# A change to a kernel

A Trainium2 kernel in Tile. Each change is traced through the code before it is run; then its result is given, and at the end why.

## The inputs

From the reference program:

~~~python
D_MODEL = 1024
BATCH = 1
SEQ = 256
DEPTH = 2
N_MIXERS = 2
HEAD_DIM = 64
FOX_HEADS = D_MODEL // HEAD_DIM
DIL_HEADS = D_MODEL // HEAD_DIM
DIL_CONFIGS = ((128, 1), (512, 4), (2048, 16))
N_DIL_GROUPS = len(DIL_CONFIGS)
ROPE_THETA = 500000.0
ROPE_DIM = HEAD_DIM // 4
D_FF = 2816
Q_BLOCK = 128
EPS = 1e-6
MACARON_WEIGHT = 0.5
N_SUBLAYERS = 3
N_FOX_LAYERS = (DEPTH + 1) // 2
N_DIL_LAYERS = DEPTH // 2
FOX_IN = 3 * FOX_HEADS * HEAD_DIM + FOX_HEADS
DIL_IN = N_DIL_GROUPS * 3 * DIL_HEADS * HEAD_DIM
kernel_name = "hybrid_fox_dilated_macaron_adaln"
_drawn_inputs = setup_inputs
def setup_inputs(seed: int = 0) -> dict:
    key = jax.random.key(seed)
    ks = jax.random.split(key, 20)
    D = D_MODEL
    nrm = jax.random.normal
    x = nrm(ks[0], (BATCH, SEQ, D), jnp.float32)
    c = nrm(ks[1], (BATCH, D), jnp.float32)
    offs = jax.random.randint(ks[2], (BATCH, 1), 0, 4096, dtype=jnp.int32)
    positions = (offs + jnp.arange(SEQ, dtype=jnp.int32)[None, :]).astype(jnp.int32)
    mod_w = nrm(ks[3], (DEPTH, D, N_SUBLAYERS * 3 * D), jnp.float32) * (0.5 * D ** -0.5)
    mod_b = nrm(ks[4], (DEPTH, N_SUBLAYERS * 3 * D), jnp.float32) * 0.01
    norm_g = 1.0 + 0.02 * nrm(ks[5], (DEPTH, N_SUBLAYERS, D), jnp.float32)
    ffn_w_gate = nrm(ks[6], (DEPTH, 2, D, D_FF), jnp.float32) * D ** -0.5
    ffn_w_up = nrm(ks[7], (DEPTH, 2, D, D_FF), jnp.float32) * D ** -0.5
    ffn_w_down = nrm(ks[8], (DEPTH, 2, D_FF, D), jnp.float32) * D_FF ** -0.5
    fox_w_in = nrm(ks[9], (N_FOX_LAYERS, D, FOX_IN), jnp.float32) * D ** -0.5
    fox_b_f = jax.random.uniform(ks[10], (N_FOX_LAYERS, FOX_HEADS), jnp.float32, 1.0, 6.0)
    fox_q_g = 1.0 + 0.02 * nrm(ks[11], (N_FOX_LAYERS, HEAD_DIM), jnp.float32)
    fox_k_g = 1.0 + 0.02 * nrm(ks[12], (N_FOX_LAYERS, HEAD_DIM), jnp.float32)
    fox_w_out = nrm(ks[13], (N_FOX_LAYERS, FOX_HEADS * HEAD_DIM, D), jnp.float32) * (FOX_HEADS * HEAD_DIM) ** -0.5
    dil_w_in = nrm(ks[14], (N_DIL_LAYERS, D, DIL_IN), jnp.float32) * D ** -0.5
    dil_q_g = 1.0 + 0.02 * nrm(ks[15], (N_DIL_LAYERS, N_DIL_GROUPS, HEAD_DIM), jnp.float32)
    dil_k_g = 1.0 + 0.02 * nrm(ks[16], (N_DIL_LAYERS, N_DIL_GROUPS, HEAD_DIM), jnp.float32)
    dil_w_out = nrm(ks[17], (N_DIL_LAYERS, DIL_HEADS * HEAD_DIM, D), jnp.float32) * (DIL_HEADS * HEAD_DIM) ** -0.5
    return {"x": x, "c": c, "positions": positions, "mod_w": mod_w, "mod_b": mod_b,
            "norm_g": norm_g, "ffn_w_gate": ffn_w_gate, "ffn_w_up": ffn_w_up,
            "ffn_w_down": ffn_w_down, "fox_w_in": fox_w_in, "fox_b_f": fox_b_f,
            "fox_q_g": fox_q_g, "fox_k_g": fox_k_g, "fox_w_out": fox_w_out,
            "dil_w_in": dil_w_in, "dil_q_g": dil_q_g, "dil_k_g": dil_k_g, "dil_w_out": dil_w_out}
def setup_inputs(seed=0):
    import zlib
    import numpy as np
    out = dict(_drawn_inputs(seed))
    spreads = {}
    factors = {'mod_b': 5.295,
     'norm_g': 8.0,
     'fox_q_g': 8.0,
     'fox_k_g': 8.0,
     'dil_q_g': 8.0,
     'dil_k_g': 8.0}
    for name, (base, spread) in spreads.items():
        noise = np.random.default_rng([zlib.crc32(name.encode()), seed]).standard_normal(out[name].shape)
        drawn = base * np.exp(spread * noise) if base else spread * noise
        out[name] = __import__('jax').numpy.asarray(drawn.astype(out[name].dtype))
    for name, factor in factors.items():
        out[name] = (out[name] * factor).astype(out[name].dtype)
    return out
~~~

## The kernel

This version passes the check below. Parts that the changes do not touch are left out, as marked.

~~~python
import heapq
from collections import deque
from contextlib import ExitStack
import concourse.bass as bass
import concourse.tile as tile
from concourse import mybir
from concourse._compat import with_exitstack
F32 = mybir.dt.float32
F32R = mybir.dt.float32r
I32 = mybir.dt.int32
BF16 = mybir.dt.bfloat16
AF = mybir.ActivationFunctionType
OP = mybir.AluOpType
AX = mybir.AxisListType
P = 128
D = 1024
S = 256
NT = S // P
KT = D // P
DFF = 2816
NF = DFF // P
H = 16
HD = 64
HG = 4
ROPE = 8
lo8, hi8 = slice(0, ROPE), slice(ROPE, 2 * ROPE)
# ... lines 27 to 32 left out
OPEN_ACCS = 2
LO_BUFS = 2
T_FOX = 3
T_DIL = 3
PV_FOX = 2
PV_DIL = 2
FOX_FIRST = (18, 7, 7, 9)
FOX_PV = (0, 0, 14, 0)
# ... lines 41 to 51 stand in the diff
MOD_DELAY = 4
ACT_DELAY = 3
NORM_FOX = 5
NORM_DIL = 9
RAWS = 4
AHEAD = 6
MAN = 0
RI_DELAY = 1
# ... lines 60 to 67 left out
HEAD_GAP = 2
# ... lines 69 to 74 left out
NG = H // HG
CUM = P
GW = HG * HD
DIL = ((128, 1), (512, 4), (2048, 16))
ND = len(DIL)
EPS = 1e-6
# ... lines 81 to 89 left out
def trunk_kernel(ctx, tc, x_in, c_in, positions, mod_w, mod_b, norm_g, w_gate, w_up, w_down,
# ... lines 91 to 93 left out
    const = ctx.enter_context(tc.tile_pool(name="const", bufs=1))
    main = ctx.enter_context(tc.tile_pool(name="main", bufs=1))
    rawp = ctx.enter_context(tc.tile_pool(name="raw", bufs=1))
    wp = ctx.enter_context(tc.tile_pool(name="wp", bufs=WBUFS))
    dp = ctx.enter_context(tc.tile_pool(name="dp", bufs=1, space=bass.MemoryType.DRAM))
    ps = ctx.enter_context(tc.tile_pool(name="ps", bufs=1, space=bass.MemoryType.PSUM))
    engines = mybir.EngineType
    ctx.enter_context(tc.manual_schedule(engines={engines.PE, engines.SP}))
    def in_order(on=True):
        return tc.manual_schedule(engines={engines.DVE, engines.Activation, engines.Pool}) if on else ExitStack()
# ... lines 104 to 113 left out
    class Timed:
        def __init__(self, key, engine, cost):
            self.key, self.engine, self.cost = key, engine, cost
# ... lines 117 to 130 left out
    def bank():
        return ps.tile([P, 512], F32, tag="bank", bufs=8, name="bank")
    def block_bank():
        return ps.tile([P, 2, S], F32, tag="bank", bufs=8, name="block_bank")
    def bank4():
        return ps.tile([P, 4, P], F32, tag="bank", bufs=8, name="bank4")
    now = [0]
    events = []
    def at(delay, fn, mod=False):
        heapq.heappush(events, (now[0] + delay, seq(), fn, mod))
# ... lines 141 to 169 left out
        x.append(main.tile([P, D], F32, tag=f"x{t}", name=f"x{t}"))
# ... lines 171 to 176 left out
    class Weights:
        def __init__(self):
            self.plan, self.raws, self.parts, self.stamps = [], [], [], []
            self.loaded = self.hi = self.lo = self.used = self.live = 0
            self.started = False
# ... lines 182 to 184 left out
                raw = rawp.tile([P] + shape, F32, tag="raw", bufs=RAWS, name="raw")
# ... lines 186 to 195 left out
            wh = wp.tile([P] + shape, F32R, tag="wh", name="wh")
# ... lines 197 to 227 left out
    mods = {}
    class Mods:
        def __init__(self, order):
            self.steps = [(v, k) for v in order for k in range(KT)]
            self.loaded, self.done, self.open = 0, 0, 0
            self.raws, self.biases, self.dst = deque(), deque(), {}
# ... lines 234 to 245 left out
        def load(self):
            if self.loaded < len(self.steps):
                (l, s, j), k = self.steps[self.loaded]
                col = (s * 3 + j) * D
                raw = rawp.tile([P, D], F32, tag="mraw", bufs=2, name="mraw")
                nc.sync.dma_start(raw, mod_w[l, k * P:(k + 1) * P, col:col + D])
                self.raws.append(raw)
                self.loaded += 1
        def run(self):
            v, k = self.steps[self.done]
            l, s, j = v
            if k == 0:
                assert not self.open
                self.open += 1
                self.acc = main.tile([P, D], F32, tag="acc", bufs=1, name="acc")
            acc, raw = self.acc, self.raws.popleft()
            dve.scalar_tensor_tensor(acc, raw, ccol[:, k:k + 1], self.bias_tile if k == 0 else acc,
                                           op0=OP.mult, op1=OP.add)
            self.done += 1
            self.load()
            if k == 0:
                self.bias(self.done - 1 + KT)
            elif k == 2:
                dst = main.tile([P, D], F32, tag=f"mod{j}", name=f"mod{j}")
                if j == 1:
                    nc.sync.dma_start(dst, dram(norm_g, (l * 3 + s) * D, [[0, P], [1, D]]))
                mods[v] = dst
            elif k == KT - 1:
                self.finish(v, acc)
        def finish(self, v, acc):
            def hi():
                if weights.live >= WBUFS:
                    return at(1, hi)
                ah = wp.tile([P, D], F32R, tag="wh", name="wh")
                al = wp.tile([P, D], F32R, tag="wl", name="wl")
                weights.live += 1
                act.copy(ah, acc)
                at(1, lambda: lo(ah, al))
            def lo(ah, al):
                dve.tensor_sub(al, acc, ah.bitcast(F32))
                for h in range(2):
                    sl = slice(h * 512, (h + 1) * 512)
                    at(MOD_DELAY, lambda sl=sl, h=h: spread(sl, ah[:, sl], al[:, sl], h))
            def spread(sl, ah, al, h):
                dst = mods[v]
                bp = bank()
                pe.matmul(bp, ones, ah, start=True, stop=False)
                pe.matmul(bp, ones, al, start=False, stop=True)
                if v[2] == 1:
                    dve.scalar_tensor_tensor(dst[:, sl], bp, 1.0, dst[:, sl], op0=OP.add, op1=OP.mult)
                elif v[2] == 2 and v[1] != 1:
                    act.activation(dst[:, sl], bp, AF.Copy, scale=0.5)
                else:
                    act.copy(dst[:, sl], bp)
# ... lines 300 to 302 left out
            at(1, hi)
    class Pump:
        def __init__(self, vectors, units):
            self.n, self.units, self.done, self.seen = len(vectors) * KT, units, 0, 0
# ... lines 307 to 309 left out
        def go(self, want, force=False):
            if self.done < want and now[0] >= quiet[1] and (
                    force or self.done < want - BEHIND or not late("dve")):
                if vectors.open and vectors.steps[vectors.done][1] == 0:
                    return
                vectors.run()
                self.done += 1
        def flush(self):
            while self.done < self.n or vectors.open:
# ... lines 319 to 321 left out
    def mm_blocks(o, k, wh, wl, first, last):
        for i in range(4):
            blk, out_i = slice(i * P, (i + 1) * P), o[i // 2][:, i % 2]
            pe.matmul(out_i, wh[:, blk], hTh[:, :, k, :], start=first and i % 2 == 0, stop=False)
            pe.matmul(out_i, wh[:, blk], hTl[:, :, k, :], start=False, stop=False)
            pe.matmul(out_i, wl[:, blk], hTh[:, :, k, :], start=False, stop=last and i % 2 == 1)
    def mm3(o, ah, al, wh, wl, first, last):
# ... lines 329 to 371 stand in the diff
                                               op0=OP.mult, op1=OP.add)
        def turn(self, h, low=True):
            if self.last:
                return
            t, tp, ks = self.t, bank4(), slice(h * 4, (h + 1) * 4)
            for k in range(4):
                pe.transpose(tp[:, k, :], self.u[h][:, k * P:(k + 1) * P], ident)
            act.copy(hTh[:, t, ks, :], tp)
            self.low = lambda: dve.tensor_sub(hTl[:, t, ks, :], tp, hTh[:, t, ks, :].bitcast(F32))
            if low:
                self.low()
    def two_tiles(n, n_first, products, pump):
        ready = []
        def run(i, t):
            products(i, ready[i], t)
# ... lines 387 to 390 left out
        for i in range(n):
            ready.append(weights.need())
            pump()
            run(i, 0)
            if i == n_first - 1:
                for q in range(n_first):
                    both(q)
            elif i >= n_first:
                both(i)
    def plan_out(n_k, src):
# ... lines 401 to 423 stand in the diff
        last_units(0, 0)
        b0.gated(0)
        b0.add(0)
        b0.gain(0)
        last_units(0, 1)
        quiet[0] = now[0] + QUIET0
        b0.gated(1)
        b0.add(1)
        b0.gain(1)
# ... lines 433 to 452 stand in the diff
        at(TURN1 + 1, lambda: b1.turn(1))
    def plan_ffn(l, i, opened):
        wg, wu = w_gate[l, i], w_up[l, i]
        def rows(src, u, c0, n):
            return src[2 * u * P:(2 * u + 2) * P, c0:c0 + n].rearrange("(k p) n -> p k n", p=P)
        def tail():
            for u in range(KT // 2):
# ... lines 460 to 470 left out
    def ffn(l, i, s, pool, n_first, new_mods, permute=False, opening=None):
# ... lines 472 to 474 left out
        def lead():
            o = [bank() for _ in range(NT)]
            def products(u, w, t):
                for kk in range(2):
                    k = 2 * u + kk
                    mm3(o[t], hTh[:, t, k, :], hTl[:, t, k, :], w[0][:, kk, :], w[1][:, kk, :], k == 0, k == KT - 1)
            two_tiles(KT // 2, n_first, products, pump)
            return o
        def proj():
            o = [block_bank() for _ in range(2)]
# ... lines 485 to 497 left out
        def evacuate(dh, dl, src):
            act.copy(dh, src)
# ... lines 500 to 504 left out
        def combine_lead(t, sg, up):
            dve.tensor_mul(sg[:, 0:256], sg[:, 0:256], up)
            def turn():
                tp = bank4()
                for b in range(2):
                    pe.transpose(tp[:, b, :], sg[:, b * P:(b + 1) * P], ident)
                ks = slice(NF - 2, NF)
                if permute:
                    half = P // NT
                    src = tp[:, 0:2, :].rearrange("p b (j r) -> p r b j", r=NT)
                    dh, dl = (a[:, :, ks, t * half:(t + 1) * half] for a in (aTh, aTl))
                else:
                    src = tp[:, 0:2, :]
                    dh, dl = (a[:, t, ks, :] for a in (aTh, aTl))
                evacuate(dh, dl, src)
            at(ACT_DELAY + t, turn)
# ... lines 521 to 539 left out
    def open_trunk(wg, wu, pool):
# ... lines 541 to 549 left out
        nc.sync.dma_start(gb8[KT:3 * KT], mod_b[0, 0:2 * D].rearrange("(k p) -> k p", p=P))
        act.activation(c8, c8, AF.Silu)
        def columns(rows, n, cols):
            cps = bank()
# ... lines 554 to 556 left out
        xT = pool.tile([P, NT, KT, P], F32, name="xT")
        outs = [[block_bank() for _ in range(2)] for _ in range(3)]
        groups, k0 = [], 0
        for n in OPEN_GROUPS:
            groups.append((k0, n))
            k0 += n
        raws, ws = {}, {}
        uses = {}
# ... lines 565 to 571 stand in the diff
                dve.tensor_scalar(xn, x[t][:, h * 512:(h + 1) * 512], rs, None, op0=OP.mult)
                tp = bank4()
                for k in range(4):
                    pe.transpose(tp[:, k, :], xn[:, k * P:(k + 1) * P], ident)
                act.copy(xT[:, t, h * 4:(h + 1) * 4, :], tp)
            return [lambda: half(0), lambda: half(1)]
        def load_mod(q, rows):
            k0, n = groups[q]
            for k in range(rows.start, rows.stop, 2):
                raw = pool.tile([P, 2, 2, 2 * P], F32, tag="oraw", bufs=8, name="oraw")
                for i in range(2):
                    one = raw[:, i, :, 0:n * P]
                    nc.sync.dma_start(one, dram(mod_w, (k + i) * P * 9 * D + k0 * P, [[9 * D, P], [D, 2], [1, n * P]]))
                    raws[q, k + i] = one
        def load_weights(q):
            k0, n = groups[q]
            for k in range(k0, k0 + n):
                rows = slice(k * P, (k + 1) * P)
                raw = rawp.tile([P, 2, 512], F32, tag="raw", bufs=RAWS, name="raw")
# ... lines 591 to 594 left out
                    raw = rawp.tile([P, 2, 512], F32, tag="raw", bufs=RAWS, name="raw")
                    nc.sync.dma_start(raw, wg[k * P:(k + 2) * P, 512:1024].rearrange("(k p) n -> p k n", p=P))
                    ws[1, k] = raw
        def split(key):
            raw = ws[key]
            wh = wp.tile([P, 2, 512], F32R, tag="wh", name="wh")
            wl = wp.tile([P, 2, 512], F32R, tag="wl", name="wl")
            act.copy(wh, raw)
# ... lines 603 to 607 left out
        def reduce(q, rows, extra=()):
            n = groups[q][1]
            for k in rows:
# ... lines 611 to 613 left out
                else:
                    dve.scalar_tensor_tensor(accs[q, k % OPEN_ACCS], raws[q, k], ccol[:, k:k + 1], accs[q, k % OPEN_ACCS],
                                                   op0=OP.mult, op1=OP.add)
                if extra:
                    extra.pop(0)()
        def modulate(q, between, meanwhile):
            k0, n = groups[q]
            cp = bank()
# ... lines 622 to 629 left out
            ks = slice(k0, k0 + n)
            sb = pool.tile([P, 2, 2], F32, tag="sb", bufs=4, name="sb")
            dve.scalar_tensor_tensor(sb[:, 1, 0:n], cp[:, n:2 * n], 1.0, scale_b[:, ks], op0=OP.add, op1=OP.add)
            dve.tensor_mul(sb[:, 1, 0:n], sb[:, 1, 0:n], g00[:, ks])
            dve.tensor_add(sb[:, 0, 0:n], cp[:, 0:n], shift_b[:, ks])
            hk = pool.tile([P, NT, 2, P], F32, tag="hk", bufs=2, name="hk")
            for i in range(n):
                dve.tensor_scalar(hk[:, :, i, :], xT[:, :, k0 + i], sb[:, 1, i:i + 1], sb[:, 0, i:i + 1],
                                        op0=OP.mult, op1=OP.add)
            for t in range(NT):
                opened[0] = act.copy(hTh[:, t, ks, :], hk[:, t, 0:n])
            meanwhile()
            for t in range(NT):
                opened[1] = dve.tensor_sub(hTl[:, t, ks, :], hk[:, t, 0:n], hTh[:, t, ks, :].bitcast(F32))
        def pieces(q):
            k0, n = groups[q]
            ks = range(k0, k0 + n)
            return [(0, k, i, i) for k in ks for i in range(2)] + [(1, k - k % 2, k % 2, 2) for k in ks]
        def products(piece):
            w, wk, i, o = piece
            wh, wl = ws[w, wk]
            k = wk + (i if w else 0)
            mm_blocks(outs[o], k, wh[:, i], wl[:, i], k == 0, k == KT - 1)
            uses[w, wk] -= 1
            if not uses[w, wk]:
                weights.release()
            tick()
# ... lines 657 to 663 left out
        halves = normalize(0) + normalize(1)
        reduce(0, range(KT - OPEN_PE), halves)
        columns(gb8, 3, gbcol)
        backlog = []
        for q in range(nq):
# ... lines 669 to 672 left out
            def between():
                for _ in range(OPEN_SPLIT):
# ... lines 675 to 687 left out
            for piece in backlog:
                products(piece)
            todo = pieces(q)
            cut = len(todo) if q == nq - 1 else max(0, len(todo) - OPEN_HOLD)
            for piece in todo[:cut]:
                products(piece)
            backlog = todo[cut:]
        return outs
    def causal(ap, nblk, base):
        nc.gpsimd.affine_select(out=ap, in_=ap, compare_op=OP.is_ge, fill=NEG, base=base,
                                pattern=[[-1, nblk * P]], channel_multiplier=1)
    def head_norm(o, pool, then):
        sq = pool.tile([P, 8, HD], F32, tag="sq", bufs=1, name="sq")
        act.activation(sq.rearrange("p a b -> p (a b)"), o, AF.Square, scale=0.125)
        ms = pool.tile([P, 8], F32, tag="hms", bufs=3, name="hms")
        dve.tensor_reduce(ms, sq, axis=AX.X, op=OP.add)
        nc.gpsimd.tensor_scalar(ms, ms, EPS, None, op0=OP.add)
        rs = pool.tile([P, 8], F32, tag="hrs", bufs=3, name="hrs")
        nc.gpsimd.tensor_tensor(rs, ms, mhalf, op=OP.pow)
        def scale():
            qn = pool.tile([P, 8, HD], F32, tag="qn", bufs=2, name="qn")
            dve.tensor_tensor(qn, o.rearrange("p (a b) -> p a b", b=HD),
                                    rs[:, :, None].to_broadcast([P, 8, HD]), op=OP.mult)
            then(qn)
        at(HEAD_GAP, scale)
    turned, keep = set(), []
    def head_transpose(qn, qT, kT, t, gain):
        turned.add((id(qT), t))
# ... lines 716 to 719 left out
        tok = slice(t * P, (t + 1) * P)
        dve.tensor_scalar(qT[:, :, tok], tp[:, 0:2, :], gain, None, op0=OP.mult)
        act.copy(kT[:, :, tok], tp[:, 2:4, :])
    def head_stack(qn, qs, ks, kl, t, gain):
        turned.add((id(qs), t))
# ... lines 725 to 727 left out
            pe.transpose(tp[:, b, :], qn[:, 2 * b:2 * b + 2, :].rearrange("p a b -> p (a b)"), ident)
        tok = slice(t * P, (t + 1) * P)
        for e in range(2):
            own, other = (slice(r * HD, (r + 1) * HD) for r in (e, 1 - e))
            q, k = tp[own, 0:2, :], tp[own, 2:4, :]
            qh, kh = qs[own, e, :, tok], ks[own, e, :, tok]
            act.activation(qh, q, AF.Copy, scale=gain[own])
# ... lines 735 to 743 stand in the diff
        def scores(i, t):
            n, m = mask(t)
            lg = bank()
            logits(i, t, lg)
            lo = pool.tile([P, 512], F32, tag="lo", bufs=LO_BUFS, name="lo")
            nm = pool.tile([P, 1], F32, tag="nm", bufs=4, name="nm")
            dve.tensor_tensor_reduce(out=lo[:, 0:n], in0=lg[:, 0:n], in1=m, scale=-1.0, scalar=BIG,
                                           op0=OP.add, op1=OP.min, accum_out=nm)
            act.activation(lo[:, 0:n], lo[:, 0:n], AF.Exp, bias=nm, scale=-1.0,
                                 accum_out=sums[:, t, i:i + 1])
            pts[i, t] = lo
        def turn(i, t):
            n, _ = mask(t)
            nb = n // P
            lo = pts[i, t]
            tp = bank4()
            for b in range(nb):
                pe.transpose(tp[:, b, :], lo[:, b * P:(b + 1) * P], ident)
            pt = pool.tile([P, 4, P], F32, tag="pt", bufs=4, name="pt")
            act.copy(pt[:, 0:nb, :], tp[:, 0:nb, :])
            pts[i, t] = pt
        def values(i, t):
            if ob[0] is None:
                ob[0] = ps.tile([P, HG // 2, NT, P], F32, tag="bank", bufs=8, name="obank")
            o = ob[0][(i % 2) * HD:(i % 2 + 1) * HD, i // 2, t, :]
# ... lines 769 to 791 stand in the diff
        for s, (i, t) in enumerate(steps):
# ... lines 793 to 800 stand in the diff
            for c0, n in cols:
                r.append((raw[:, :, c:c + n], w[u * kk * P:(u + 1) * kk * P, c0:c0 + n].rearrange("(k p) n -> p k n", p=P)))
                c += n
            return r
        for u in range(KT // kk):
            weights.plan.append(([kk, sum(n for _, n in cols)], lambda raw, u=u: loads(raw, u)))
    def in_proj(width, kk, pump, n_first=0):
        o = [bank() for _ in range(NT)]
        def products(u, wt, t):
            for i in range(kk):
                k = u * kk + i
                mm3(o[t][:, 0:width], hTh[:, t, k, :], hTl[:, t, k, :], wt[0][:, i, :], wt[1][:, i, :],
                    k == 0, k == KT - 1)
        two_tiles(KT // kk, n_first, products, pump)
        return o
    def fox_tables():
# ... lines 817 to 825 left out
        nc.gpsimd.affine_select(out=tri, in_=tri, compare_op=OP.is_ge, fill=0.0, base=0,
# ... lines 827 to 833 left out
        for i, gsrc in enumerate((fox_q_g, fox_k_g)):
            for r in range(2):
                nc.sync.dma_start(gcol[r * HD:(r + 1) * HD, i:i + 1], gsrc.rearrange("o d -> d o"))
# ... lines 837 to 840 left out
        gain = const.tile([P, 1], F32, name="fgain")
        dve.scalar_tensor_tensor(gain, gcol[:, 0:1], HD ** -0.5, gcol[:, 1:2], op0=OP.mult, op1=OP.mult)
        tabs["fox"] = masks, tri, neg1, idr, gain, bf
    def plan_fox():
        w = fox_w_in[0]
        for kind, g in FOX_ORDER:
            if kind == "v":
                plan_in(w, [(2 * D + g * GW, GW)] + ([(3 * D, H)] if g == 0 else []), 2 if g == 0 else 4)
            else:
                plan_in(w, [(g * GW, GW), (D + g * GW, GW)], 2)
        plan_out(KT, fox_w_out[0])
    def fox(l, pool, n_first):
        pump = Pump(MODS_FOX, PUMP_FOX)
        masks, tri, neg1, idr, gain, bf = tabs["fox"]
        done = set()
        oTh = [pool.tile([P, KT, P], F32R, tag=f"oTh{t}", name=f"oTh{t}") for t in range(NT)]
        oTl = [pool.tile([P, KT, P], F32R, tag=f"oTl{t}", name=f"oTl{t}") for t in range(NT)]
# ... lines 858 to 860 left out
        def forget(v):
# ... lines 862 to 866 left out
            act.activation(e, e, AF.Exp, scale=-1.0)
# ... lines 868 to 871 left out
            def log():
                dve.tensor_scalar(u, e, 1.0, None, op0=OP.add)
                act.activation(ln, u, AF.Ln)
                dve.scalar_tensor_tensor(d, u, -1.0, e, op0=OP.add, op1=OP.subtract)
                dve.reciprocal(ru, u)
                dve.tensor_mul(d, d, ru)
            def close():
                dve.tensor_sub(ln, d, ln)
                for r in (0, 2 * H):
                    dve.scalar_tensor_tensor(fl[:, :, r:r + H], z, 0.0, ln, op0=OP.min, op1=OP.add)
            at(2, log)
            at(4, close)
        def cumulate():
            turned.add("cum")
            for t in range(NT):
                cols = slice(t * P, (t + 1) * P)
                cp = bank()[0:CUM, 0:P]
                for b in range(t + 1):
                    pe.matmul(cp, fl[:, b, :], tri if b == t else neg1, start=b == 0, stop=b == t)
                act.copy(ncum[:, cols], cp)
                low = slice(2 * H, 3 * H)
                dve.tensor_sub(ncum[low, cols], cp[low, :], ncum[low, cols].bitcast(F32))
        def heads(g, qT, kT):
            def logits(i, t, lg):
                assert "cum" in turned and all((id(qT), q) in turned for q in range(t + 1))
                h = g * HG + i
                lo_p, pair, n = (i % 2) * HD, i // 2, (t + 1) * P
                pe.matmul(lg[:, 0:S], idr[:, h:h + 1].to_broadcast([CUM, P]), ncum, start=True, stop=False)
                pe.matmul(lg[:, 0:n], qT[lo_p:lo_p + HD, pair, t * P:(t + 1) * P],
                          kT[lo_p:lo_p + HD, pair, 0:n], start=False, stop=True)
            return (logits, lambda t: ((t + 1) * P, masks[t]),
                    lambda i, t: [vt[g][b][:, i * HD:(i + 1) * HD] for b in range(t + 1)])
        vt = {}
        qkT = {}
        def do_v(g):
# ... lines 907 to 909 left out
            for t in range(NT):
                act.copy(v[t], vp[t][:, 0:GW])
            if g == 0:
                forget(vp)
                at(CUM_DELAY, cumulate)
            vt[g] = v
        def do_qk(g):
            qk = in_proj(2 * GW, 2, pump, n_first if FOX_ORDER[0] == ("qk", g) else 0)
            qT = pool.tile([P, 2, S], F32, tag="qT", bufs=2, name="qT")
            kT = pool.tile([P, 2, S], F32, tag="kT", bufs=2, name="kT")
            for t in range(NT):
                head_norm(qk[t], pool, lambda qn, t=t: at(
# ... lines 922 to 928 stand in the diff
            else:
                do_qk(g)
                do_heads(g)
        out_phase(KT, lambda t, k: oTh[t][:, k, :], lambda t, k: oTl[t][:, k, :], l, 1, pump, done)
    def rope_tables(pool, cpool):
        n8 = ROPE
        def tiny(name, dt=F32):
# ... lines 936 to 946 left out
        dve.tensor_tensor(ang, pf[:, :, None].to_broadcast([P, NT, n8]),
                                inv[:, None, :].to_broadcast([P, NT, n8]), op=OP.mult)
        ah = tiny("angh", F32R)
        dve.tensor_copy(ah, ang)
        al = tiny("angl")
        dve.tensor_sub(al, ang, ah.bitcast(F32))
        rnd = tiny("rnd")
        def wrap(v):
            dve.tensor_scalar(rnd, v, MAGIC, None, op0=OP.add)
# ... lines 956 to 960 left out
        first = True
        for cst in reversed(INV_2PI):
            for part in (al, ah.bitcast(F32)):
                o = turns if first else term
                dve.tensor_scalar(o, part, cst, None, op0=OP.mult)
                yield from wrap(o)
                if not first:
                    dve.tensor_add(turns, turns, term)
                    yield from wrap(turns)
                first = False
        res = []
        for name, shift in (("cos", 0.25), ("sin", 0.0)):
            a = tiny(name)
            dve.tensor_scalar(a, turns, shift, None, op0=OP.add)
# ... lines 975 to 981 left out
    def dil_tables():
        pool = const
        gb = main.tile([P, 2, ND, HD], F32, tag="gy", bufs=2, name="gb")
        gcol = pool.tile([P, 2, ND], F32, name="gcol")
        for i, gsrc in enumerate((dil_q_g, dil_k_g)):
            nc.sync.dma_start(gb[:, i], dram(gsrc, 0, [[0, P], [HD, ND], [1, HD]]))
            for r in range(2):
                nc.sync.dma_start(gcol[r * HD:(r + 1) * HD, i, :], gsrc[0].rearrange("g d -> d g"))
        cos, sin = yield from rope_tables(pool, const)
        gain = pool.tile([P, ND], F32, name="gain")
        dve.scalar_tensor_tensor(gain, gcol[:, 0], HD ** -0.5, gcol[:, 1], op0=OP.mult, op1=OP.mult)
        for r in range(2):
            dve.memset(gain[r * HD:r * HD + 2 * ROPE, :], HD ** -0.5)
        ctab = pool.tile([P, NT, ND, 2, 2 * ROPE], F32, name="ctab")
        stab = pool.tile([P, NT, ND, 2, 2 * ROPE], F32, name="stab")
        for t in range(NT):
            for i in range(2):
                cb = cos[:, t, None, :].to_broadcast([P, ND, ROPE])
                sb = sin[:, t, None, :].to_broadcast([P, ND, ROPE])
# ... lines 1001 to 1007 left out
        its = {}
        for b in range(2, 4):
            its[b] = main.tile([P, P], I32, tag="junk", bufs=2, name="mi")
            nc.gpsimd.iota(its[b], pattern=[[-1, P]], base=P, channel_multiplier=1)
# ... lines 1012 to 1019 left out
        for t in range(NT):
            m = masks[t]
            for b in range(4):
# ... lines 1023 to 1026 left out
                nc.gpsimd.affine_select(out=m[:, b, :], in_=m[:, b, :], compare_op=OP.is_ge, fill=NEG, base=off,
                                        pattern=[[-NT, P]], channel_multiplier=NT)
                if window < S:
                    nc.gpsimd.affine_select(out=m[:, b, :], in_=m[:, b, :], compare_op=OP.is_ge, fill=NEG,
                                            base=window - off, pattern=[[NT, P]], channel_multiplier=-NT)
        tabs["dil"] = masks, ctab, stab, gain
    def plan_dil():
        w = dil_w_in[0]
        def col(g, i, hg):
            return (g * 3 + i) * D + hg * GW
        for hg in range(NG):
            for g in range(ND):
                plan_in(w, [(col(g, 0, hg), GW), (col(g, 1, hg), GW)], 2)
            plan_in(w, [(col(0, 2, hg), GW), (col(1, 2, hg), GW)], 2)
            plan_in(w, [(col(2, 2, hg), GW)], 4)
        plan_out(KT, dil_w_out[0])
    def dilated(l, pool, n_first):
        pump = Pump(MODS_DIL, PUMP_DIL)
        masks, ctab, stab, gain = tabs["dil"]
        done = set()
        oTh = [pool.tile([P, KT, P], F32R, tag=f"oTh{t}", name=f"oTh{t}") for t in range(NT)]
        oTl = [pool.tile([P, KT, P], F32R, tag=f"oTl{t}", name=f"oTl{t}") for t in range(NT)]
        def rope(qn, t, g):
            q4 = qn.rearrange("p (i h) d -> p i h d", i=2)
            a = pool.tile([P, 2, HG, 2 * ROPE], F32, tag="ra", bufs=1, name="ra")
            b = pool.tile([P, 2, HG, 2 * ROPE], F32, tag="rb", bufs=1, name="rb")
            def tab(tb, sl, n):
                return tb[:, t, g, :, None, sl].to_broadcast([P, 2, HG, n])
            both = slice(0, 2 * ROPE)
# ... lines 1056 to 1058 left out
            dve.tensor_tensor(q4[:, :, :, both], a, b, op=OP.add)
        def heads(qTs, kTs, vs):
            def logits(i, t, lg):
                assert all((id(q), r) in turned for q in qTs for r in range(NT))
                lo_p, pair = (i % 2) * HD, i // 2
                c = 0
                qs, ks, kl = qTs[0], *kTs[0]
                e, tok, own = i % 2, slice(t * P, (t + 1) * P), slice(lo_p, lo_p + HD)
                pe.matmul(lg[:, 0:S], qs[:, e, pair, tok], ks[:, e, pair, :], start=True, stop=False)
                pe.matmul(lg[:, 0:S], qs[own, e, pair, tok], kl[own, pair, :], start=False, stop=True)
                c = S
                for g in range(1, ND):
                    keys = slice(t * P, (t + 1) * P)
                    n = P
                    pe.matmul(lg[:, c:c + n], qTs[g][lo_p:lo_p + HD, pair, t * P:(t + 1) * P],
                                     kTs[g][lo_p:lo_p + HD, pair, keys], start=True, stop=True)
                    c += n
            def vblk(i, t):
                hs = slice(i * HD, (i + 1) * HD)
                return [vs[0][0][:, hs], vs[1][0][:, hs], vs[t][1][:, hs], vs[t][2][:, hs]]
            return logits, lambda t: (4 * P, masks[t].rearrange("p b n -> p (b n)")), vblk
        for hg in range(NG):
            last = hg == NG - 1
            qTs, kTs = [], []
            for g in range(ND):
                qk = in_proj(2 * GW, 2, pump, n_first if hg == 0 and g == 0 else 0)
                if g == 0:
                    qT = pool.tile([P, 2, 2, S], F32R, tag="qs", name="qs")
                    kT = (pool.tile([P, 2, 2, S], F32R, tag="ks", name="ks"),
                          pool.tile([P, 2, S], F32R, tag="kl", name="kl"))
                else:
                    qT = pool.tile([P, 2, S], F32, tag=f"qT{g}", bufs=1, name=f"qT{g}")
                    kT = pool.tile([P, 2, S], F32, tag=f"kT{g}", bufs=1, name=f"kT{g}")
# ... lines 1092 to 1105 stand in the diff
                act.copy(v.rearrange("p g n -> p (g n)"), vp[t])
                vs[t] += [v[:, 0, :], v[:, 1, :]]
            vp = in_proj(GW, 4, pump)
            for t in range(NT):
                v = pool.tile([P, GW], F32, tag=f"w{t}", bufs=1, name=f"w{t}")
                act.copy(v, vp[t][:, 0:GW])
                vs[t].append(v)
        out_phase(KT, lambda t, k: oTh[t][:, k, :], lambda t, k: oTl[t][:, k, :], l, 1, pump, done)
    def permute_tokens():
        half = P // NT
        spill = dp.tile([S, D], F32, name="spill")
        for t in range(NT):
            nc.sync.dma_start(spill[t * P:(t + 1) * P, :], x[t])
        def reload():
            for r in range(NT):
                x[r] = main.tile([P, D], F32, tag=f"x{r}", name=f"xp{r}")
                nc.sync.dma_start(x[r], spill.rearrange("(j r) d -> r j d", r=NT)[r])
        at(4, reload)
# ... lines 1124 to 1130 left out
    with tc.tile_pool(name="open", bufs=1) as op, in_order():
        opening = open_trunk(w_gate[0, 0], w_up[0, 0], op)
    with tc.tile_pool(name="ffnA", bufs=1) as fp, in_order(MAN & 1):
# ... lines 1134 to 1138 left out
    with tc.tile_pool(name="fox", bufs=1) as ap, in_order(MAN & 4):
# ... lines 1140 to 1142 left out
    with tc.tile_pool(name="ffnB", bufs=1) as fp, in_order(MAN & 2):
        at(20, permute_tokens)
# ... lines 1145 to 1151 left out
    with tc.tile_pool(name="dil", bufs=1) as ap, in_order(MAN & 8):
# ... lines 1153 to 1155 left out
    with tc.tile_pool(name="ffnC", bufs=1) as fp, in_order(MAN & 2):
# ... lines 1157 to 1160 left out
_OUTS = [((1, S, D), 'float32')]
# ... lines 1162 to 1181 left out
~~~

## The check

Each version is built for the chip and then run in the instruction-level simulator with its race detector on. The run must end, and the outputs must be finite and agree with the reference within bounds. A version can fail by a data race, a semaphore race, a deadlock, NaN or inf, wrong values, a read of memory that it has not written, or a refusal by the build. The simulator fills memory that was never written with NaN and refuses most reads of bytes that still belong to an earlier tile. Tile gives a tile its slot at its first write; tiles of one tag take their slots in the order in which the code first writes them, while other ready work may be reordered; a deadlock over slots is found when the kernel is built.

## Change 1, to the kernel above

~~~diff
--- before.py
+++ after.py
@@ -41,11 +41,20 @@
 CUM_DELAY = 9
 FOX_ORDER = (("qk", 0), ("v", 0), ("v", 1), ("qk", 1), ("qk", 2), ("qk", 3), ("v", 2), ("v", 3))
 DIL_FIRST = 12
+LAST_FIRST = 10
+LAST_PV = 0
+FOX_TILES = ()
+DIL_TILES = 1
+NORM_LAST = 8
 DIL_PV = 20
 WBUFS = 7
 LAG = 4
 FIRST = 4
 TURN1 = 3
+LAST_CUTS = (0, 512, 768, 1024)
+TURN0 = 3
+GATE1 = 2
+LOW0 = 0
 PUMP_FFN = 50
 PUMP_FOX = 32
 PUMP_DIL = 70
@@ -329,43 +338,52 @@
         pe.matmul(o, ah, wh, start=first, stop=False)
         pe.matmul(o, ah, wl, start=False, stop=False)
         pe.matmul(o, al, wh, start=False, stop=last)
-    def square(t, h, ss):
+    def square(t, i, sl, ss):
         junk = main.tile([P, 512], BF16, tag="junk", bufs=2, name="junk")
-        act.activation(junk, x[t][:, h * 512:(h + 1) * 512], AF.Square, scale=1.0 / 32.0,
-                             accum_out=ss[:, h:h + 1])
-    def rms_scale(ss):
-        ms = main.tile([P, 1], F32, tag="msq", bufs=4, name="msq")
-        dve.scalar_tensor_tensor(ms, ss[:, 0:1], EPS, ss[:, 1:2], op0=OP.add, op1=OP.add)
+        act.activation(junk[:, 0:sl.stop - sl.start], x[t][:, sl], AF.Square, scale=1.0 / 32.0,
+                             accum_out=ss[:, i:i + 1])
+    def rms_scale(ss, n=2):
+        for i in range(1, n):
+            ms = main.tile([P, 1], F32, tag="msq", bufs=4, name="msq")
+            dve.scalar_tensor_tensor(ms, ss[:, 0:1] if i == 1 else prev, EPS if i == 1 else 0.0, ss[:, i:i + 1],
+                                     op0=OP.add, op1=OP.add)
+            prev = ms
         rs = main.tile([P, 1], F32, tag="rs", bufs=4, name="rs")
         nc.gpsimd.tensor_tensor(rs, ms, mhalf[:, 0:1], op=OP.pow)
         return rs
     class Boundary:
-        def __init__(self, t, ys, l, s):
-            self.t, self.ys, self.gate = t, ys, mods[l, s, 2]
+        def __init__(self, t, ys, cuts, l, s):
+            self.t, self.ys, self.gate, self.cuts = t, ys, mods[l, s, 2], cuts
             self.next = (l, s + 1) if s < 2 else (l + 1, 0)
             self.last = self.next[0] * 3 + self.next[1] >= n_sub
-            self.ss = main.tile([P, 2], F32, tag="ss", bufs=4, name="ss")
+            self.ss = main.tile([P, 3], F32, tag="ss", bufs=4, name="ss")
             self.g, self.u = {}, {}
         def half(self, h):
             return slice(h * 512, (h + 1) * 512)
-        def gated(self, h):
-            self.g[h] = main.tile([P, 512], F32, tag="gy", bufs=2, name="gy")
-            dve.tensor_mul(self.g[h], self.ys[h], self.gate[:, self.half(h)])
-        def add(self, h):
-            t, sl = self.t, self.half(h)
-            dve.tensor_add(x[t][:, sl], x[t][:, sl], self.g[h])
+        def gated(self, i):
+            sl = self.cuts[i]
+            n = sl.stop - sl.start
+            self.g[i] = main.tile([P, 512], F32, tag="gy", bufs=2, name="gy")[:, 0:n]
+            dve.tensor_mul(self.g[i], self.ys[i][:, 0:n], self.gate[:, sl])
+        def add(self, i):
+            t, sl = self.t, self.cuts[i]
+            dve.tensor_add(x[t][:, sl], x[t][:, sl], self.g[i])
             if self.last:
                 dst = out[0].rearrange("(j r) d -> r j d", r=NT)[t] if n_sub > 3 else out[0, t * P:(t + 1) * P, :]
                 nc.sync.dma_start(dst[:, sl], x[t][:, sl])
             else:
-                square(t, h, self.ss)
-        def gain(self, h):
+                square(t, i, sl, self.ss)
+        def gain(self, i):
             if not self.last:
-                self.u[h] = main.tile([P, 512], F32, tag="u", bufs=3, name="u")
-                dve.tensor_mul(self.u[h], x[self.t][:, self.half(h)], mods[self.next + (1,)][:, self.half(h)])
+                sl = self.cuts[i]
+                h = sl.start // 512
+                if h not in self.u:
+                    self.u[h] = main.tile([P, 512], F32, tag="u", bufs=3, name="u")
+                dve.tensor_mul(self.u[h][:, sl.start - h * 512:sl.stop - h * 512], x[self.t][:, sl],
+                               mods[self.next + (1,)][:, sl])
         def root(self):
             if not self.last:
-                self.rs = rms_scale(self.ss)
+                self.rs = rms_scale(self.ss, len(self.cuts))
         def scale(self, h):
             if not self.last:
                 dve.scalar_tensor_tensor(self.u[h], self.u[h], self.rs, mods[self.next + (0,)][:, self.half(h)],
@@ -401,23 +419,25 @@
         for k in range(n_k):
             weights.plan.append(([D], lambda raw, k=k: [(raw, src[k * P:(k + 1) * P, :])]))
     def out_phase(n_k, ah, al, l, s, pump, ready=None):
-        ys = [[bank() for _ in range(2)] for _ in range(NT)]
-        def products(k, w, t, halves=(0, 1)):
+        cuts = [[slice(0, 512), slice(512, D)], [slice(a, b) for a, b in zip(LAST_CUTS, LAST_CUTS[1:])]]
+        ys = [[bank() for _ in cuts[t]] for t in range(NT)]
+        def products(k, w, t, which=None):
             while ready is not None and (k, t) not in ready:
                 tick()
-            for h in halves:
-                sl = slice(h * 512, (h + 1) * 512)
-                mm3(ys[t][h], ah(t, k), al(t, k), w[0][:, sl], w[1][:, sl], k == 0, k == n_k - 1)
+            for h in which or range(len(cuts[t])):
+                sl = cuts[t][h]
+                mm3(ys[t][h][:, 0:sl.stop - sl.start], ah(t, k), al(t, k), w[0][:, sl], w[1][:, sl],
+                    k == 0, k == n_k - 1)
         two_tiles(n_k - LAG, 0, products, pump)
         ws = []
         pump.flush()
-        b0, b1 = (Boundary(t, ys[t], l, s) for t in range(NT))
-        def last_units(t, h):
+        b0, b1 = (Boundary(t, ys[t], cuts[t], l, s) for t in range(NT))
+        def last_units(t, h, done=False):
             for i in range(LAG):
                 if len(ws) <= i:
                     ws.append(weights.need())
                 products(n_k - LAG + i, ws[i], t, (h,))
-                if t == 1 and h == 1:
+                if done:
                     weights.release()
                 if i % 2:
                     tick()
@@ -433,20 +453,30 @@
         b0.root()
         b0.scale(0)
         b0.scale(1)
-        at(3, lambda: b0.turn(0, False))
-        at(4, lambda: b0.turn(1, False))
-        at(2, lambda: b1.gated(0))
-        at(3, lambda: b1.add(0))
+        at(TURN0, lambda: b0.turn(0, False))
+        at(TURN0 + 1, lambda: b0.turn(1, False))
+        at(GATE1, lambda: b1.gated(0))
+        if LOW0 == 0:
+            at(3, lambda: b1.add(0))
         at(3, lambda: b0.last or b0.low())
-        last_units(1, 0)
-        last_units(1, 1)
+        if LOW0 == 1:
+            at(3, lambda: b1.add(0))
+        if LOW0 > 1:
+            at(LOW0, lambda: b1.add(0))
+        n = len(cuts[1])
+        for i in range(n):
+            last_units(1, i, i == n - 1)
+            if 0 < i < n - 1:
+                b1.gated(i)
+                b1.add(i)
         quiet[0:2] = now[0] + QUIET1, now[0] + QUIETM
-        b1.gated(1)
-        b1.add(1)
+        b1.gated(n - 1)
+        b1.add(n - 1)
         b1.gain(0)
         b1.root()
         b0.last or b0.low()
-        b1.gain(1)
+        for i in range(1, n):
+            b1.gain(i)
         b1.scale(0)
         b1.scale(1)
         at(TURN1, lambda: b1.turn(0))
@@ -565,7 +595,7 @@
         def normalize(t):
             ss = main.tile([P, 2], F32, tag="ss", bufs=4, name="ss")
             for h in range(2):
-                square(t, h, ss)
+                square(t, h, slice(h * 512, (h + 1) * 512), ss)
             rs = rms_scale(ss)
             def half(h):
                 xn = main.tile([P, 512], F32, tag="u", bufs=3, name="u")
@@ -735,9 +765,10 @@
             act.copy(kh, k)
             dve.scalar_tensor_tensor(qs[other, e, :, tok], q, gain[own], qh.bitcast(F32), op0=OP.mult, op1=OP.subtract)
             dve.tensor_sub(kl[own, :, tok], k, kh.bitcast(F32))
-            act.copy(ks[other, e, :, tok], k)
-    def attention(g, first, gap, delays, pv_first, logits, mask, vblk, oTh, oTl, done, pool):
-        steps = [(i, t) for i in range(HG) for t in range(NT)]
+            act.copy(ks[other, e, :, tok], kh.bitcast(F32))
+    def attention(g, first, gap, delays, pv_first, logits, mask, vblk, oTh, oTl, done, pool, by_tile=False):
+        steps = [(i, t) for t in range(NT) for i in range(HG)] if by_tile else \
+            [(i, t) for i in range(HG) for t in range(NT)]
         ob = [None] * NT
         sums = pool.tile([P, NT, HG], F32, tag="sums", bufs=2, name="sums")
         pts = {}
@@ -769,23 +800,23 @@
             vb = vblk(i, t)
             for b, v in enumerate(vb):
                 pe.matmul(o, v, pts[i, t][:, b, :], start=b == 0, stop=b == len(vb) - 1)
-        def close():
+        def close(ts):
             ri = pool.tile([P, NT, HG], F32, tag="ri", bufs=2, name="ri")
-            dve.reciprocal(ri, sums)
+            dve.reciprocal(ri[:, ts], sums[:, ts])
             wide = pool.tile([P, NT, HG, HD], F32, tag="on", bufs=2, name="wide")
-            act.copy(wide, ri[:, :, :, None].to_broadcast([P, NT, HG, HD]))
-            at(RI_DELAY, lambda: normalize(wide))
-        def normalize(wide):
+            act.copy(wide[:, ts], ri[:, ts, :, None].to_broadcast([P, ts.stop - ts.start, HG, HD]))
+            at(RI_DELAY, lambda: normalize(ts, wide))
+        def normalize(ts, wide):
             rb = ps.tile([P, HG // 2, NT, P], F32, tag="bank", bufs=8, name="rbank")
             for pair in range(HG // 2):
-                for t in range(NT):
+                for t in range(ts.start, ts.stop):
                     cols = wide[:, t, 2 * pair:2 * pair + 2, :].rearrange("p a b -> p (a b)")
                     pe.transpose(rb[:, pair, t, :], cols, ident)
             on = pool.tile([P, HG // 2, NT, P], F32, tag="on", bufs=2, name="on")
-            act.copy(on, rb)
-            dve.tensor_mul(on, ob[0], on)
+            act.copy(on[:, :, ts], rb[:, :, ts])
+            dve.tensor_mul(on[:, :, ts], ob[0][:, :, ts], on[:, :, ts])
             ks = slice(2 * g, 2 * g + 2)
-            for t in range(NT):
+            for t in range(ts.start, ts.stop):
                 act.copy(oTh[t][:, ks, :], on[:, :, t, :])
                 dve.tensor_sub(oTl[t][:, ks, :], on[:, :, t, :], oTh[t][:, ks, :].bitcast(F32))
                 done.update(((2 * g, t), (2 * g + 1, t)))
@@ -793,8 +824,12 @@
             base = first + s * gap
             at(base, lambda i=i, t=t: scores(i, t))
             at(base + delays[0], lambda i=i, t=t: turn(i, t))
-            at(max(pv_first + s * gap, base + sum(delays)), lambda i=i, t=t: values(i, t))
-        at(max(pv_first, first + sum(delays)) + (len(steps) - 1) * gap, close)
+            end = max(pv_first + s * gap, base + sum(delays))
+            at(end, lambda i=i, t=t: values(i, t))
+            if by_tile and i == HG - 1:
+                at(end, lambda t=t: close(slice(t, t + 1)))
+        if not by_tile:
+            at(end, lambda: close(slice(0, NT)))
     def plan_in(w, cols, kk):
         def loads(raw, u):
             r, c = [], 0
@@ -922,7 +957,8 @@
                     NORM_FOX + t - HEAD_GAP, lambda: head_transpose(qn, qT, kT, t, gain)))
             qkT[g] = qT, kT
         def do_heads(g):
-            attention(g, FOX_FIRST[g], 1, (T_FOX, PV_FOX), FOX_PV[g], *heads(g, *qkT[g]), oTh, oTl, done, pool)
+            attention(g, FOX_FIRST[g], 1, (T_FOX, PV_FOX), FOX_PV[g], *heads(g, *qkT[g]), oTh, oTl, done, pool,
+                      by_tile=g in FOX_TILES)
         for kind, g in FOX_ORDER:
             if kind == "v":
                 do_v(g)
@@ -1092,14 +1128,15 @@
                 for t in range(NT):
                     def then(qn, t=t, g=g, qT=qT, kT=kT):
                         rope(qn, t, g)
-                        at(NORM_DIL + t - HEAD_GAP,
+                        at((NORM_LAST if last else NORM_DIL) + t - HEAD_GAP,
                            lambda: head_transpose(qn, qT, kT, t, gain[:, g:g + 1]) if g else
                            head_stack(qn, qT, *kT, t, gain[:, 0:1]))
                     head_norm(qk[t], pool, then)
                 qTs.append(qT)
                 kTs.append(kT)
             vs = [[] for _ in range(NT)]
-            attention(hg, DIL_FIRST, 1 if last else 2, (T_DIL, PV_DIL), DIL_PV, *heads(qTs, kTs, vs), oTh, oTl, done, pool)
+            attention(hg, LAST_FIRST if last else DIL_FIRST, 1 if last else 2, (T_DIL, PV_DIL),
+                      LAST_PV if last else DIL_PV, *heads(qTs, kTs, vs), oTh, oTl, done, pool, by_tile=last and DIL_TILES)
             vp = in_proj(2 * GW, 2, pump)
             for t in range(NT):
                 v = pool.tile([P, 2, GW], F32, tag=f"v{t}", bufs=1, name=f"v{t}")
~~~

### Trace

**Step 1. Hunks in order.**
- Constants: `LAST_CUTS = (0, 512, 768, 1024)`, `LAST_FIRST = 10`, `LAST_PV = 0`, `NORM_LAST = 8`, `DIL_TILES = 1`, `FOX_TILES = ()`, `TURN0 = 3`, `GATE1 = 2`, `LOW0 = 0`.
- `square`, `rms_scale`: take a slice and a count. Tags `junk`, `msq`; `ss` grows to `[P, 3]`.
- `Boundary`: indexed by cut. Tags `gy`, `u`.
- `out_phase`: `ys` becomes 2 banks for t=0 and 3 for t=1, all tag `bank`, bufs=8. Every out phase is affected.
- Tail of `out_phase`: loop over cuts, same delays.
- `normalize(t)` in the opening passes a slice.
- `head_stack`: `ks[other]` now copies `kh`.
- `attention`: `by_tile` order; `close` and `normalize` take token-tile slices.
- Fox passes `by_tile=g in FOX_TILES`, always false. Dilated uses the new constants and `by_tile` for the last group.

**Step 2. Norm sums.** With two cuts, the loop in `rms_scale` runs once: `ss0 + EPS + ss1`, as before. With three, i=1 gives `ss0 + EPS + ss1` and i=2 adds 0.0 and `ss2` to `prev`. `ss[:, 2]` is written by `add(2)` before `root`. For t=0 column 2 is unwritten and unread. The opening keeps `[P, 2]` with n=2. Closed by `len(self.cuts)`.

**Step 3. Boundary slices.** For t=1: cut 0 is 0:512, cut 1 512:768, cut 2 768:1024. `gain(1)` makes `u[1]` and writes 0:256; `gain(2)` finds h=1 present and writes 256:512. `scale(1)` then reads all 512 columns, all written. `gy` has two slots; each is written and then read by the following `add`. The one PSUM operand of `gated` is `ys[i][:, 0:n]`, legal for the Vector engine.

**Step 4. Does `b1.gated(0)` precede its last product?** `last_units(1, 0)` ticks after i=1 and i=3, so a delay of 2 fires after the fourth product. Extra ticks could come only from `while ready is not None and (k, t) not in ready`. For the last dilated group, values end at 10+5+7=22 and t=1 is done at 23. Taking two ticks per unit (tested in step 7), V projection takes 12 and the first four out units 8, giving 20; `last_units(0, ·)` brings 24. So (6,1) and (7,1) are ready before `last_units(1, 0)`. This closes.

**Step 5. `by_tile`.** Steps 0..3 are t=0, so close(0) follows the fourth values call at tick 18. All four heads cover both partition halves and both pairs of `ob[0][:, :, 0:1]`. The slices of `ri`, `wide`, `rb` and `on` are written before they are read. Each values group opens and stops before the next starts, so a later `start` clears only bits of finished sums; the Trainium skill's PSUM page says data stays. V tiles exist at tick 12, values start at 15. The last transposes come at 8+1=9, before the scores at 10. `qs` is rewritten at 20+8=28, after the preceding group's last scores at 12+14=26.

**Step 6. `head_stack`.** `kh` is written by `act.copy(kh, k)` above it, on `own` partitions, and is read through `bitcast(F32)`. The other half then holds the rounded high part, multiplied by the low part of q. The low part of q times the low part of k is lost, which is negligible.

**Step 7. PSUM slots: what does the fifth `ys` bank meet?** The tick line of `two_tiles` is among the left-out lines. The constants fit two ticks per unit: V of group 0 takes 4 units = 8, plus `CUM_DELAY` 9 = 17, just under `FOX_FIRST[0]` = 18; and qk3 (8) plus v2 (4) = 12 fits `FOX_PV[2] = 14`.

Fox group 2 starts at G. Its values run from G+14 to G+21, `close` is at G+21, `normalize` at G+22. Group 3 starts after qk3, at G+8. Call that 0:
- group 2: last values 13, close 13, normalize 14. Its `obank` lives until that normalize.
- group 3: scores s at 9+s, turn s at 12+s, values s at 14+s.
- v2 and v3 take 8 ticks, so `out_phase` opens `ys` at 8. k=0..3 depend on groups 0 and 1, already done. By tick 10 all five `ys` banks are open and stay open through k=0..3, past tick 14.

**Step 8. Tick 13.** Group 3 issues turn 1, then scores 4. `lo` has `LO_BUFS = 2`; lo2 and lo3 hold its slots. lo4's first write is the `tensor_tensor_reduce` that reads lg4. It needs lo2 freed, which needs the transposes of turn 2 at tick 14. So lg4 stays held until turn 2 has run.

**Step 9. Tick 14.** The heap orders by time, then `seq()`. Group 3's events were pushed at 0: values 0, turn 2, scores 5. Group 2's `normalize` was pushed at 13 by `close`, so it comes after them. PE follows code order, as `manual_schedule` includes it.
- values 0 first writes group 3's `obank`. Held: 5 `ys` + old `obank` + lg4 = 7; this takes the eighth.
- turn 2 needs `tp = bank4()`, a ninth.

Who could free one? `ys` needs later out products. The old `obank` needs `dve.tensor_mul`, which waits on `rb` transposes issued later on PE. The new `obank` needs later values and its own normalize. lg4 needs turn 2 itself. Nothing frees a slot without the blocked transpose or a PE instruction behind it. Before the change, `ys` held four and `tp` was the eighth. So the five-bank allocation makes a cycle.

**Step 10. Could freedom elsewhere break it?** Vector and Scalar work may be reordered, but each candidate release depends on a PE instruction after turn 2. Only a different tick count in the left-out lines would move normalize ahead.

**Step 11. Remaining place.** The last dilated group: the preceding group's normalize is at 35 and the last group starts at 36, so there is one `obank`. Its peak is 5+1+1+1=8, which fits.

**Step 12. Weighing.** Arithmetic, slices and values hold as traced. The forecast is a slot deadlock on tag `bank` in the fox out phase, found when the kernel is built. The remaining doubt is the unseen tick placement.

Verdict before the run: it deadlocks (chance of passing: 24 in 100).

### Result

The version deadlocked.

~~~text
DeadlockException: Deadlock detected!
Tile table0_7141 (needed by I-7254, InstMemset from kernel.py::1062) is waiting for a slot of tag 'table0' (without tag= or offset=, a tile's tag is its name) of pool 'const' (bufs=1); all of that tag's slots are held by table0_1007.
Tile table1_7142 (needed by I-7274, InstMemset from kernel.py::1062) is waiting for a slot of tag 'table1' (without tag= or offset=, a tile's tag is its name) of pool 'const' (bufs=1); all of that tag's slots are held by table1_1008.
Tile lo_3834 (needed by I-3836, InstCustomDveAnt from kernel.py::133) is waiting for a slot of tag 'lo' (without tag= or offset=, a tile's tag is its name) of pool 'fox' (bufs=2); all of that tag's slots are held by lo_3779, lo_3803.
Tile bank4_3852 (needed by I-3853, InstMatmult from kernel.py::133) is waiting for a slot of tag 'bank' of pool 'ps' (bufs=8); all of that tag's slots are held by bank_3707, bank_3708, bank_3709, bank_3710, bank_3711, bank_3831, obank_3631, obank_3850.
Tile wh_3946 (needed by I-3948, InstTensorCopy from kernel.py::133) is waiting for a slot of tag 'wh' (without tag= or offset=, a tile's tag is its name) of pool 'wp' (bufs=7); all of that tag's slots are held by wh_3628, wh_3669, wh_3695, wh_3750, wh_3792, wh_3847, wh_3910.
Tile acc_4225 (needed by I-4226, InstTensorScalarPtr from kernel.py::133) is waiting for a slot of tag 'acc' (without tag= or offset=, a tile's tag is its name) of pool 'main' (bufs=1); all of that tag's slots are held by acc_3577.
Tile raw_4015 (needed by I-4016, InstDMACopy from kernel.py::196) is waiting for a slot of tag 'raw' (without tag= or offset=, a tile's tag is its name) of pool 'raw' (bufs=4); all of that tag's slots are held by raw_3771, raw_3817, raw_3885, raw_3929.
If the tiles on a line above must be live at the same time, raise bufs= for their tag or give some of them another tag.
  line 1216, in kernel: nc, arrays = build(inputs)
  line 1211, in build: with tile.TileContext(nc) as tc:
~~~

## Trying a fix

Step 9 found it: `bank_3707` to `bank_3711` are the five `ys`, `bank_3831` is lg4 waiting for `lo_3834`, `obank_3631` and `obank_3850` are groups 2 and 3, and `bank4_3852` is turn 2's ninth request. Group 3's first values must follow group 2's normalize; `FOX_PV` already sets that tick.

~~~diff
--- before.py
+++ after.py
@@ -38,5 +38,5 @@
 PV_DIL = 2
 FOX_FIRST = (18, 7, 7, 9)
-FOX_PV = (0, 0, 14, 0)
+FOX_PV = (0, 0, 14, 15)
 CUM_DELAY = 9
 FOX_ORDER = (("qk", 0), ("v", 0), ("v", 1), ("qk", 1), ("qk", 2), ("qk", 3), ("v", 2), ("v", 3))
~~~

Values 0 moves to tick 15. At tick 14 turn 2 takes the eighth bank, frees lo2 and lets lg4 go; normalize then gets its `rbank` and releases `obank_3631` before the new `obank`. Later ticks need 5+1+1+1=8. At most three `pt` tiles are live, of four. The tick spacing is likely two per unit, and the feed-forward out phases, which the deadlock hid, also hold five banks. These two doubts remain. Chance of passing: 72 in 100.

The patched version passed the check.

The run confirms that one tick is enough and that the feed-forward phases fit; the patched version was not run on a chip. The patch cures the fault and keeps all five banks. It gives up one tick of overlap for group 3's values.

The tick spacing was a guess at left-out lines. "`FOX_PV` already sets that tick" is false: its entry was 0, so `base + sum(delays)` did. "Which the deadlock hid" is false of the feed-forward phase before fox.

## Why change 1 failed

The deciding rule comes from the code (`bufs=8`, PE in written order through `manual_schedule`) and from the build message: a slot whose release lies behind the blocked PE instruction is never freed. The earlier kernel opened four `ys` banks in this phase, so `tp` was the eighth. That slot let turn 2 run while two output banks were held.

On a chip. The build stops while the instructions are being ordered, so no program exists and nothing reaches a chip.

The trace in hindsight. Steps 8 and 9 decided it, and both hold. Step 7 rested on the left-out tick line of `two_tiles`, inferring two ticks per unit. The failing build agrees with the resulting order, and so does the pass after a shift of one tick. Step 11's fit of eight banks in the last dilated group was open while the build stopped in fox; the patched version still opens five `ys` there and passed. Its heading "Remaining place" is false: the feed-forward out phases open five `ys` too, and the trace did not count them. Step 6's "negligible" was not quantified, but the patched version's outputs, with that line in place, stayed within bounds. Nor is that loss new: the old line copied `k` into the same `F32R` tile of which `kh` is a slice, so it rounded `k` in the same way.

To carry over. When a change adds a long-lived tile to a tag whose other holders are still in flight, count every holder at each new request, including those that wait on another full tag, as the logits bank here waits on `lo`. Then check whether every release needs the blocked instruction or one behind it on the same in-order engine. If so, the build deadlocks; one release that does not is enough to let that request through.
